# A change to a kernel

A Trainium2 kernel in raw Bass. Each change is traced through the code before it is run; then its result is given, and at the end why.

## The inputs

From the reference program:

~~~python
D_MODEL = 1024
BATCH = 1
SEQ = 256
DEPTH = 2
N_MEM = 256
RMS_EPS = 1e-6
MAX_POS_OFFSET = 1024
MASK_VALUE = -1e30
SSM_GROUPS = 32
SSM_GROUP_CH = 16
SSM_WIDTH = SSM_GROUPS * SSM_GROUP_CH
SSM_STATE = 64
MLA_HEADS = 8
MLA_Q_RANK = 512
MLA_KV_RANK = 256
MLA_NOPE = 64
MLA_ROPE = 32
MLA_V = 64
MLA_WIDTH = MLA_HEADS * MLA_V
ROPE_THETA = 10000.0
Q_BLOCK = 128
HG_HEADS = 4
HG_DK = 128
HG_DV = 128
HG_WIDTH = HG_HEADS * HG_DK
HG_CHUNK = 64
X_HEADS = 4
X_HEAD_DIM = 128
X_WIDTH = X_HEADS * X_HEAD_DIM
D_FF = -(-(8 * D_MODEL) // (3 * 256)) * 256
N_BRANCH = 3
IN_SPLITS = [SSM_WIDTH, MLA_Q_RANK, MLA_KV_RANK, MLA_ROPE,
             HG_HEADS * HG_DK, HG_HEADS * HG_DK, HG_HEADS * HG_DV, HG_HEADS * HG_DV,
             N_BRANCH * D_MODEL]
D_IN = sum(IN_SPLITS)
HEAD_DIM = 64
A_HEADS = 8
A_KV = 1
A_WINDOW = 128
A_QBLOCK = 128
B_HEADS = 8
B_KV = 2
CMP_LEN = 32
CMP_STRIDE = 16
CMP_HIDDEN = 256
SLC_LEN = 64
SLC_TOPN = 8
WIN_LEN = 512
B_QBLOCK = 128
C_HEADS = 16
def setup_inputs(seed=0):
    out = dict(first_inputs(seed))
    for name, value in second_inputs(seed + 1).items():
        if name != "x":
            out[name + "_2"] = value
    return out
def setup_inputs(seed=0):
    import zlib
    import numpy as np
    out = dict(_drawn_inputs(seed))
    spreads = {}
    factors = {'ssm_lam_re': 64.0,
     'ssm_lam_im': 3.712,
     'ssm_b_re': 5.275,
     'ssm_b_im': 5.169,
     'ssm_c_re': 5.256,
     'ssm_c_im': 5.194,
     'ssm_log_step': 3.943,
     'mla_q_norm': 8.0,
     'mla_kv_norm': 4.61,
     'norm_cross': 7.441,
     'norm_mem': 4.862,
     'b_ada_2': 8.0,
     'norm_g_2': 8.0,
     'a_sinks_2': 22.211,
     'cmp_pe_k_2': 8.0,
     'cmp_w1_k_2': 5.437,
     'cmp_w2_k_2': 5.116,
     'cmp_pe_v_2': 8.0,
     'final_g_2': 7.38}
    for name, (base, spread) in spreads.items():
        noise = np.random.default_rng([zlib.crc32(name.encode()), seed]).standard_normal(out[name].shape)
        drawn = base * np.exp(spread * noise) if base else spread * noise
        out[name] = __import__('jax').numpy.asarray(drawn.astype(out[name].dtype))
    for name, factor in factors.items():
        out[name] = (out[name] * factor).astype(out[name].dtype)
    return out
~~~

## The kernel

This version passes the check below. Parts that the changes do not touch are left out, as marked.

~~~python
from contextlib import ExitStack
import math
import numpy as np
import concourse.bass as bass
from concourse import mybir
F32 = mybir.dt.float32
I32 = mybir.dt.int32
U8 = mybir.dt.uint8
ALU = mybir.AluOpType
ACT = mybir.ActivationFunctionType
AXX = mybir.AxisListType.X
P = 128
S = 256
# ... lines 14 to 43 left out
HD = 64
# ... lines 45 to 49 left out
def shape_constants():
# ... lines 51 to 57 left out
    parts["steps"] = np.broadcast_to(np.arange(S), (P, S))
    parts["freq"] = np.broadcast_to((10000.0 ** (-(np.arange(P) % 16).astype(np.float32) / 16.0))[:, None], (P, 1))
# ... lines 60 to 73 left out
    parts["cos2"] = np.cos(ang)
    parts["sin2"] = np.sin(ang)
# ... lines 76 to 98 left out
class Jobs:
    def __init__(self, names, work_done, work_free, bank, first=0):
        self.at = {n: first + i for i, n in enumerate(names)}
# ... lines 102 to 127 left out
class Ring:
    def __init__(self, pieces, landed, done, ring):
        self.pieces, self.landed, self.done, self.ring = pieces, landed, done, ring
        self.at = {p[0]: i for i, p in enumerate(pieces)}
        assert len(self.at) == len(pieces)
    def load(self, sp, before):
        for n, (key, src, kt, cols, last_job, _) in enumerate(self.pieces):
# ... lines 135 to 169 left out
class Attention:
# ... lines 171 to 179 left out
    def pe(self, nc, pe, i):
# ... lines 181 to 199 left out
        if 0 <= i - LAG - 1 < len(self.u):
# ... lines 201 to 210 left out
            for s, v in enumerate(vs):
# ... lines 212 to 217 left out
    def act(self, nc, act, i):
        if i < len(self.u):
# ... lines 220 to 224 left out
            for t in range(TT):
                n = u["keys"][t]
                ins = nc.scalar.activation(self.probs[:, i % PROBS, t, 0:n], b[:, t * S:t * S + n], ACT.Exp,
                                           bias=self.stat(i, 1)[:, t:t + 1], scale=u["scale"],
# ... lines 229 to 240 left out
    def dve(self, nc, dve, link, i):
        if i < len(self.u):
# ... lines 243 to 248 left out
            scaled = u["scale"] == 1.0
# ... lines 250 to 258 left out
            if not scaled:
                link(ins)
                ins = nc.vector.tensor_scalar(self.stat(i, 1), most, -u["scale"], None, ALU.mult)
# ... lines 262 to 287 left out
PAIR_LAG = 2
class PairAttention:
    def __init__(self, units, jobs, ojobs, sems, psum, scratch, stats, ident, base=0):
# ... lines 291 to 294 left out
        self.steps = len(units) + PAIR_LAG + 1
# ... lines 296 to 298 left out
    def row(self, i, h, t, n):
        at = 768 * (i % (PAIR_LAG + 1)) + (128 * h if t == 0 else 256 + 256 * h)
# ... lines 301 to 311 left out
    def pe(self, nc, pe, i):
        if i < len(self.u):
# ... lines 314 to 317 left out
            for at, (q, k) in enumerate(u["parts"]):
# ... lines 319 to 325 left out
        if 0 <= i - PAIR_LAG < len(self.u):
            j = i - PAIR_LAG
# ... lines 328 to 340 left out
        if 0 <= i - PAIR_LAG - 1 < len(self.u):
            j = i - PAIR_LAG - 1
# ... lines 343 to 351 left out
            for s, v in enumerate(vs):
# ... lines 353 to 358 left out
    def act(self, nc, act, i):
# ... lines 360 to 373 left out
        if 0 <= i - PAIR_LAG < len(self.u):
            j = i - PAIR_LAG
# ... lines 376 to 383 left out
    def dve(self, nc, dve, link, i):
# ... lines 385 to 431 left out
        if 0 <= i - PAIR_LAG - 1 < len(self.u):
            u = self.u[i - PAIR_LAG - 1]
# ... lines 434 to 437 left out
def pair_masks(const):
    return [(lambda b: b.rearrange("p h (a k) -> p h a k", k=P)[:, :, 0:4:3, :],
             const("causal").unsqueeze(1).unsqueeze(1).broadcast_to([P, 2, 2, P]))]
def pair_jobs(units, fill=None):
    names = []
    for i in range(len(units) + PAIR_LAG + 1):
        if i < len(units):
            names += [f"{units[i]} scores {n}" for n in range(2)]
        if 0 <= i - PAIR_LAG < len(units):
            u = units[i - PAIR_LAG]
            names += [f"{u} turned {s}" for s in range(1 if u.endswith("cmp") else 2)]
        names += [x for x in (fill or {}).get(i, []) if not x.startswith(("silu", "part"))]
    return names
def tensor_helpers(nc, pe, jobs, ojobs, ring, m):
    ones, ident = m["const"]("ones"), m["const"]("ident")
# ... lines 453 to 461 left out
    def sum_squares_after(name, source, squares, before, summed, nth, outputs, between=None):
# ... lines 463 to 474 left out
    def transposed(name, pieces, c0, src, kt, widths=(P, P), ready=None, tile_ready=None,
# ... lines 476 to 481 left out
        for n, width in enumerate(widths):
# ... lines 483 to 491 left out
    def natural(name, pieces, src, kt, tiles, c0=0, width=512):
        b = jobs.begin(pe, name)
        w = [ring.arrived(pe, p) for p in pieces]
        for n, t in enumerate(tiles):
# ... lines 496 to 532 left out
def approximate_root(nc, dst, src, n, eps):
    return nc.scalar.activation(dst, src, ACT.Abs_reciprocal_sqrt, scale=1.0 / n, bias=eps)
def refine_root(V, link, total, r, t, n):
    link(V.scalar_tensor_tensor(out=t, in0=r, scalar=-0.5 / n, in1=r, op0=ALU.mult, op1=ALU.mult))
    link(V.scalar_tensor_tensor(out=t, in0=total, scalar=n * EPS, in1=t, op0=ALU.add, op1=ALU.mult))
    return V.scalar_tensor_tensor(out=r, in0=t, scalar=1.5, in1=r, op0=ALU.add, op1=ALU.mult)
# ... lines 539 to 545 left out
def causal_masks(const):
    return [(lambda b: b.rearrange("p (a k) -> p a k", k=P)[:, 0:4:3, :],
             const("causal").unsqueeze(1).broadcast_to([P, 2, P]))]
def attention_jobs(units, fill=None):
    names = []
    for i in range(len(units) + LAG + 1):
# ... lines 552 to 555 left out
        names += [x for x in (fill or {}).get(i, []) if not x.startswith(("silu", "part"))]
# ... lines 557 to 579 left out
def layer_plan(layer, before):
# ... lines 581 to 586 left out
    for n, m in enumerate(HG_STEPS):
# ... lines 588 to 600 left out
    names += ["mq rope", "mq0", "mq1", "krope swap", "mq swap", "mk0", "mk1", "mv0", "mv1"]
# ... lines 602 to 611 left out
def layer_o_plan(layer):
    names = ["square latents", "hg out 0", "hg out 1", "ssm out 0", "ssm out 1"] + [f"mla heads{c}" for c in range(4)]
    names += ["square xc", "mem heads0", "mem heads1", "square xf"]
# ... lines 615 to 620 left out
    def wide(key, w, c0, cols, last, of=layer):
        for h in range(2):
            piece(f"{key}.{h}", w, 4 * h, 4, c0, cols, last, of)
# ... lines 624 to 689 left out
def load_raw(eng, layer, a, m, raw_in):
    flag, braw, craw = m["flag"], m["braw"], m["craw"]
# ... lines 692 to 694 left out
    param(braw[:, 0], a["ssm_b_re"][layer].rearrange("(j g) p h -> (g p) j h", g=2))
    param(braw[:, 1], a["ssm_b_im"][layer].rearrange("(j g) p h -> (g p) j h", g=2))
    param(craw[:, 0], a["ssm_c_re"][layer].rearrange("(i g) h p -> (g h) i p", g=8))
    param(craw[:, 1], a["ssm_c_im"][layer].rearrange("(i g) h p -> (g h) i p", g=8))
def first_block_layer(nc, block, layer, a, m, sems, books):
# ... lines 700 to 707 left out
    const, ident, ones = m["const"], m["const"]("ident"), m["const"]("ones")
# ... lines 709 to 753 left out
    bT, cT, braw, craw, rows, srows = (m[n] for n in ("bT", "cT", "braw", "craw", "rows", "srows"))
# ... lines 755 to 760 left out
    step, log_r, turns, mod, absturns, rad, sin_, cos_ = (small(i) for i in range(8))
# ... lines 762 to 790 left out
    for c in range(MLA_H // 2):
# ... lines 792 to 794 left out
        mla_units.append(dict(
# ... lines 796 to 800 left out
            masks=pair_masks(const),
# ... lines 802 to 805 left out
    for h in range(X_H):
        mem_units.append(dict(
            name=X_UNITS[h], keys=(S, S), scale=1.0 / math.sqrt(128), halves=2,
# ... lines 809 to 819 left out
    def _(pe):
# ... lines 821 to 880 left out
        for n, part in enumerate(("re", "im")):
# ... lines 882 to 886 left out
        for n, part in enumerate(("re", "im")):
# ... lines 888 to 917 left out
        for n, level in enumerate(HG_STEPS):
# ... lines 919 to 974 left out
        def ssm_out(i):
# ... lines 976 to 978 left out
            for nth, (w, by, part) in enumerate(((0, 0, 0), (2, 1, 1), (1, 1, 0), (1, 0, 1))):
# ... lines 980 to 997 left out
        def queries(name, tiles, width, heads, c0):
            b = jobs.begin(pe, name)
            for i, tile in enumerate(tiles):
# ... lines 1001 to 1008 left out
        def swap16(name, x, width, after):
            b = jobs.begin(pe, name)
            jobs.evacuated(pe, after)
            close(nc.tensor.matmul(b[:, 0:width], const("swap16"), x, start=True, stop=True))
        pe.wait_ge(sig["latents_normed"], 6)
        queries("mq rope", (0, 1), ROPE, 4, NOPE)
# ... lines 1015 to 1017 left out
        swap16("mq swap", qR, 2 * S, "mq rope")
# ... lines 1019 to 1121 left out
        for u in range(FF_STEPS + DOWN_STEPS):
            down = u >= FF_STEPS
            for job, made in PRODUCTS.items():
                b = jobs.begin(pe, f"{job}{u}")
                for i, p in enumerate(made):
# ... lines 1127 to 1143 left out
    def _(act):
# ... lines 1145 to 1155 left out
        def copy(name, dst, width=2 * S, rows_=P, func=ACT.Copy, scale=1.0):
# ... lines 1157 to 1159 left out
            jobs.release(nc.scalar.activation(dst, b, func, scale=scale), name)
# ... lines 1161 to 1173 left out
        nc.scalar.activation(sin_, turns, ACT.Sin, scale=TWO_PI)
        nc.scalar.activation(cos_, absturns, ACT.Sin, scale=-TWO_PI, bias=m["halfpi"]).then_inc(sig["lam_ready"], 1)
# ... lines 1176 to 1178 left out
        def angles(n):
# ... lines 1180 to 1185 left out
            for i in range(4):
                th = turns[:, 4 * n + i:4 * n + i + 1]
                nc.scalar.activation(t[:, 1, i, :], const("steps"), ACT.Copy, scale=th)
                ins = nc.scalar.activation(t[:, 0, i, :], const("steps"), ACT.Identity, scale=th, bias=m["round"])
            ins.then_inc(sig["angles"], 1)
        def tables(n):
# ... lines 1192 to 1194 left out
            nc.scalar.activation(t[:, 0], t[:, 0], ACT.Sin, scale=-TWO_PI, bias=m["halfpi"])
            nc.scalar.activation(t[:, 1], t[:, 1], ACT.Sin, scale=-TWO_PI).then_inc(sig["tables"], 1)
# ... lines 1197 to 1227 left out
        jobs.release(nc.scalar.activation(cT[:, 2], b, ACT.Copy, scale=-1.0), "cT re")
# ... lines 1229 to 1241 left out
        for n in range(len(HG_STEPS)):
# ... lines 1243 to 1251 left out
            if n == 4:
                tables(0)
                if layer == 0:
                    act.wait_ge(sig["rope_angles"], 1)
                    link(nc.scalar.activation(m["rope_sin"][:, :], turning, ACT.Sin))
                    nc.scalar.activation(m["rope_cos"][:, :], whole_turn, ACT.Sin, scale=-1.0,
# ... lines 1258 to 1286 left out
        copy("mq rope", qR, scale=1.0 / math.sqrt(QK))
        for n in range(2):
            copy(f"mq{n}", qN[:, 2 * n:2 * n + 2, :], scale=1.0 / math.sqrt(QK))
# ... lines 1290 to 1327 left out
        def tail_squares(c):
# ... lines 1329 to 1333 left out
            if layer:
                act.wait_ge(next_sig["par_ready"], 1)
                for k in (2 * c, 2 * c + 1):
                    ins = nc.scalar.activation(gained_square(k), xT[:, k, :], ACT.Square, scale=nfinal(k))
# ... lines 1338 to 1351 left out
    def _(pool):
# ... lines 1353 to 1355 left out
        nc.gpsimd.tensor_copy(srows.rearrange("j (g p) -> j g p", g=2),
                              m["steps_in"].unsqueeze(2).broadcast_to([NPAIR, 2, 64])).then_inc(sig["steps_spread"], 1)
# ... lines 1358 to 1364 left out
        for c, sign in enumerate((1.0, -1.0)):
            for g, half in enumerate(("even", "odd")):
                dst = Cm[c].rearrange("p (i g n) -> p i g n", i=4, g=2)[:, :, g, :]
                ins = nc.gpsimd.tensor_scalar(dst, craw[:, c], const(half), sign, ALU.mult, ALU.mult)
# ... lines 1369 to 1375 left out
    def _(dve):
        link = Chain(dve, dve_step)
        V = nc.vector
# ... lines 1379 to 1418 left out
        def rope_angles():
# ... lines 1420 to 1424 left out
            link(V.tensor_scalar(ang, pos, const("freq"), None, ALU.mult))
# ... lines 1426 to 1444 left out
        link(V.scalar_tensor_tensor(out=turns, in0=lim, scalar=1.0 / TWO_PI, in1=step, op0=ALU.mult, op1=ALU.mult))
        link(V.tensor_scalar(mod, turns, ROUND, ROUND, ALU.add, ALU.subtract))
        link(V.tensor_tensor(turns, turns, mod, ALU.subtract))
        V.scalar_tensor_tensor(out=absturns, in0=turns, scalar=-1.0, in1=turns, op0=ALU.mult,
# ... lines 1449 to 1468 left out
        cb = [c.unsqueeze(2).broadcast_to([P, NPAIR, 16]) for c in (cre, cim)]
        V.tensor_tensor(tb[0], braw[:, 0], cb[0], ALU.mult)
        V.tensor_tensor(tb[1], braw[:, 1], cb[1], ALU.mult)
        V.tensor_tensor(tb[2], braw[:, 1], cb[0], ALU.mult)
        link(V.tensor_tensor(tb[3], braw[:, 0], cb[1], ALU.mult))
        for c, op in enumerate((ALU.subtract, ALU.add)):
# ... lines 1475 to 1494 left out
        if layer == 0:
# ... lines 1496 to 1500 left out
            link(V.tensor_tensor(memT, memT, rstd[:, S:2 * S].unsqueeze(1).broadcast_to([P, KT, S]), ALU.mult))
# ... lines 1502 to 1521 left out
        def exponents(n):
            level = HG_STEPS[n]
            e = E[n % 2]
            if level == "128":
                c4 = cum.rearrange("p (h c) n -> p h c n", c=4)
                e4 = e.rearrange("p (h c n) -> p h c n", h=HG_H, c=4)
                end = [c4[:, :, c, CHUNK:CHUNK + 1].broadcast_to([P, HG_H, CHUNK]) for c in range(4)]
# ... lines 1529 to 1533 left out
                V.tensor_tensor(e4[:, :, 0, :], tot.unsqueeze(2).broadcast_to([P, HG_H, CHUNK]), run[0],
# ... lines 1535 to 1537 left out
            if mm == CHUNK:
                c2 = cum.rearrange("p (n two) c -> p n two c", two=2)
                key, qry = c2[:, :, 0, 1:CHUNK + 1], c2[:, :, 1, 1:CHUNK + 1]
                mid_k = c2[:, :, 0, CHUNK:CHUNK + 1].broadcast_to([P, 8, CHUNK])
                mid_q = c2[:, :, 1, 0:1].broadcast_to([P, 8, CHUNK])
                e3 = e.rearrange("p (n two c) -> p n two c", two=2, c=CHUNK)
                dk, dq = e3[:, :, 0, :], e3[:, :, 1, :]
            else:
# ... lines 1546 to 1548 left out
                mid = v[:, :, :, 0, mm - 1:mm].broadcast_to([P, 16, blocks, mm])
# ... lines 1550 to 1564 left out
        def gather(n):
# ... lines 1566 to 1571 left out
            mask = m["levels"][:, li * P:(li + 1) * P].unsqueeze(1).broadcast_to([P, HG_H, P])
            for t, dst in enumerate((A0[:, :, 0:P], A1)):
# ... lines 1574 to 1614 left out
        def scan(p):
            j = 2 * p
            tb = tab[(p // 2) % 2]
            cos_b, sin_b = (tb[:, c, j % 4:j % 4 + 2, :].unsqueeze(2).broadcast_to([P, 2, 2, S]) for c in range(2))
# ... lines 1619 to 1629 left out
            for i in range(2):
                r = rad[:, j + i:j + i + 1].broadcast_to([P, S])
# ... lines 1632 to 1658 left out
        def rope(name, x):
            n = x.shape[1]
            b = jobs.full(dve, name)[:, 0:n * S].rearrange("p (n t) -> p n t", t=S)
            cs, sn = (m[c][:, :].unsqueeze(1).broadcast_to([P, n, S]) for c in ("rope_cos", "rope_sin"))
            sw = swapped[:, 0:n * S].rearrange("p (n t) -> p n t", t=S)
            V.tensor_tensor(sw, b, sn, ALU.mult)
            jobs.release(V.tensor_tensor(x, x, cs, ALU.mult), name)
            jobs.evacuated(dve, name)
            link(V.tensor_tensor(x, x, sw, ALU.add))
        if layer == 0:
            dve.wait_ge(sig["rope_tables"], 1)
        rope("krope swap", krope.unsqueeze(1))
        rope("mq swap", qR)
# ... lines 1672 to 1693 left out
        def residual(prefix, before=None):
# ... lines 1695 to 1734 left out
        def mix_tokens():
            t = [[hT[:, 4 * half:4 * half + 4, n * P:(n + 1) * P] for n in range(2)] for half in range(2)]
            dve.wait_ge(sig["normed"], 3 * KT)
            for i, (x, y) in enumerate(((t[0][1], t[0][0]), (t[1][1], mixed[0]), (t[1][1], t[0][1]),
# ... lines 1739 to 1788 left out
            link(V.tensor_tensor(ffT[:, 2 * u:2 * u + 2, :].rearrange("p m (n t) -> p m n t", n=2), whole[:, 0],
                                 whole[:, 1], ALU.mult))
            dve.sem_inc(sig["ff_ready"], 1)
            if u in (4, 8):
                mix_down_tokens(u // 4 - 1, range(4))
            if u < 3:
                ada_store(V, dve, link, m, ojobs, *ADA_GAP[layer][u])
        mix_down_tokens(2, (1, 2, 3))
        for u in range(FF_STEPS, FF_STEPS + DOWN_STEPS):
            mix_down(u, (3,))
            c = 2 * (u - FF_STEPS)
            x = [[xT[:, c + m_, n * P:(n + 1) * P] for n in range(2)] for m_ in range(2)]
            def add(to, what):
                return V.tensor_tensor(to, to, what, ALU.add)
            dve.wait_ge(sig["parts_copied"], u + 1)
            b = jobs.full(dve, f"a{u}")
            link(add(x[0][0], one[:, 0:P]))
            jobs.release(add(x[0][0], b[:, S:S + P]), f"a{u}")
            b = jobs.full(dve, f"b{u}")
            link(V.tensor_tensor(two[:, 0:P], one[:, 0:P], b[:, 0:P], ALU.add))
            jobs.release(V.tensor_tensor(four[:, 0:P], two[:, 0:P], b[:, S:S + P], ALU.add), f"b{u}")
            if u + 1 < FF_STEPS + DOWN_STEPS:
                mix_down(u + 1, (0, 1))
            jobs.evacuated(dve, f"b{u}")
            add(x[0][1], four[:, 0:P])
            link(add(x[1][1], four[:, 0:P]))
            link(add(x[1][0], two[:, 0:P]))
            b = jobs.full(dve, f"c{u}")
            add(x[1][1], b[:, 0:P])
            link(add(x[1][0], b[:, 0:P]))
            jobs.release(add(x[1][0], b[:, S:S + P]), f"c{u}")
            if u + 1 < FF_STEPS + DOWN_STEPS:
                mix_down(u + 1, (2,))
            if u == FF_STEPS + 1:
                if layer == 0:
                    params("next params", m["par"][1], next_sig["par_ready"])
                    norm_memory(later_mem, 1, next_sig["mem_normed"])
                else:
                    b = jobs.full(dve, "next params")
                    jobs.release(V.tensor_copy(m["par2"][:, 0:NROWS2], b[:, 0:NROWS2]), "next params")
                    jobs.evacuated(dve, "next params")
                    dve.sem_inc(next_sig["par_ready"], 1)
            if u == FF_STEPS + DOWN_STEPS - 1:
                add_squares(V, dve, link, next_sig["squares"], next_sig["summed"], lambda c: hT[:, 2 * c:2 * c + 2, :], 0)
                if layer:
                    add_squares(V, dve, link, next_sig["gained"], next_sig["gained_summed"], m["gained_pair"], 0)
            b = jobs.full(dve, f"d{u}")
            jobs.release(add(x[0][1], b[:, 0:P]), f"d{u}")
            for job in "acd":
                jobs.evacuated(dve, f"{job}{u}")
            dve.sem_inc(sig["down_added"], 1)
A_UNITS = [f"a{c}" for c in range(4)]
B_UNITS = [f"b{c} {branch}" for c in range(4) for branch in ("slc", "win", "cmp")]
AB_UNITS = A_UNITS + B_UNITS
C_UNITS = [f"c{c}" for c in range(8)]
AB_FILL = {0: ["kvc"], 1: ["ks", "vs"], 2: ["k swap0", "kw swap", "qb0"], 3: ["qb swap0", "hidden k"],
# ... lines 1845 to 1856 stand in the diff
SECOND_O += [f"b heads{c}" for c in range(3)] + ["ada13 turned", "b heads3", "square 2"]
SECOND_O += [f"ada1{n} turned" for n in (4, 5)] + [f"c heads{c}" for c in range(8)] + ["square 3"]
ROWS2 = {}
for _name, _n in (("nfinal", 8), ("ng0", 8), ("ng1", 8), ("final", 8), ("pe_k", 16), ("pe_v", 16)):
    ROWS2[_name] = (sum(n for _, n in ROWS2.values()), _n)
NROWS2 = sum(n for _, n in ROWS2.values())
def second_plan():
    names = ["ada10", "square 0", "square 1", "ada11", "ada12", "qa0", "qa1", "ka", "va", "qa swap0", "qa swap1", "ka swap"]
    names += ["kw", "vw"] + pair_jobs(AB_UNITS, AB_FILL)
    names += [f"even out{c}" for c in range(4)]
    names += ["ada14", "ada15", ] + ODD_FIRST
    names += pair_jobs(C_UNITS, C_FILL)
    names += [f"odd out{c}" for c in range(4)] + [f"final{n}" for n in range(4)]
    return names
def second_pieces(a):
    out = []
    def piece(key, w, k0, kt, c0, cols, last, of=0):
        source = [w[of, k0 * P:(k0 + kt) * P, c0:c0 + cols].rearrange("(k p) n -> p k n", p=P)]
        out.append((key, source, kt, cols, last, 1))
    def wide(key, w, c0, cols, last, of=0):
        for h in range(2):
            piece(f"{key}.{h}", w, 4 * h, 4, c0, cols, last, of)
    def ada(n):
        wide(f"ada1{n}", a["w_ada_2"], 512 * n, 512, f"ada1{n}", 1)
    for n in range(3):
        ada(n)
    w = a["w_in_even_2"]
    wide("qa", w, E_QA, 512, "qa1")
    wide("kva", w, E_KA, 128, "va")
    wide("kvwg", w, E_KW, 280, "vw")
    wide("kvcs", w, E_KC, 512, "vs")
    wide("qb", w, E_QB, 512, "qb1")
    for x in "kv":
        for n in range(2):
            piece(f"w1{x}.{n}", a[f"cmp_w1_{x}_2"], 8 * n, 8, 0, CMP_H, f"hidden {x}")
    wide("zb", w, E_ZB, 512, "zb3")
    wide("za", w, E_ZA, 512, "za3")
    ada(3)
    for n in range(2):
        wide(f"even out{n}", a["w_out_even_2"], 512 * n, 512, f"even out{2 * n + 1}")
    for n in (4, 5):
        ada(n)
    w = a["w_in_odd_2"]
    def seven(key, w, c0):
        for h in range(2):
            piece(f"{key}.{h}", w, 4 * h, 4, c0, 512, f"{key.upper()} {'cd'[h]}")
# ... lines 1903 to 1911 stand in the diff
        wide(f"odd out{n}", a["w_out_odd_2"], 512 * n, 512, f"odd out{2 * n + 1}")
    return out
NPARAM2 = len(ROWS2)
def load_second_params(eng, a, m, param_in):
    rows = m["rows2"]
    def param(dst, src):
        eng.dma_start(dst, src).then_inc(param_in, 16)
    def row(name, src):
        at, n = ROWS2[name]
        param(rows[at:at + n, :], src)
    vec = "(a p) -> a p"
    row("nfinal", a["norm_final"].rearrange(vec, p=P))
    row("ng0", a["norm_g_2"][0].rearrange(vec, p=P))
    row("ng1", a["norm_g_2"][1].rearrange(vec, p=P))
    row("final", a["final_g_2"].rearrange(vec, p=P))
    row("pe_k", a["cmp_pe_k_2"][0].rearrange("(m l) d -> m (l d)", l=2))
    row("pe_v", a["cmp_pe_v_2"][0].rearrange("(m l) d -> m (l d)", l=2))
def second_block(nc, block, a, m, sems, books, out):
    shared = sems["shared"]
    dve_step, act_step = shared["dve_step"], shared["act_step"]
    negmax_ready, rows_ready = shared["negmax_ready"], shared["rows_ready"]
    sig = sems["named"][DEPTH]
    psum = m["psum"]
    jobs, ojobs, ring = books[DEPTH]
    ojobs_before = books[DEPTH - 1][1]
    const, ident, ones = m["const"], m["const"]("ident"), m["const"]("ones")
    xT, hT, par, rstd, rows, ada = m["xT"], m["hT"], m["par2"], m["rstd"], m["rows2"], m["ada"]
    G, QKr, SCR = m["G"], m["QK"], m["SCR"]
    probs, turned = m["probs"], m["turned"]
    qa, qb, z = m["ql"], m["uT"], m["memT"]
    sq = QKr[:, 2048:4096].rearrange("p (k t) -> p k t", t=S)
    gained_sq = QKr[:, 0:2048].rearrange("p (k t) -> p k t", t=S)
    swapped = SCR[:, 0:512].rearrange("p (n t) -> p n t", t=S)
    second_sum = m["newton"][:, S:2 * S]
    raw = QKr[:, 0:1024].rearrange("p (n t) -> p n t", t=S)
    vc = QKr[:, 1024:1280]
    kS = G[:, 0:512].rearrange("p (g t) -> p g t", t=S)
    kW = G[:, 512:1024].rearrange("p (g t) -> p g t", t=S)
    kA = G[:, 1024:1280]
    vS = G[:, 1280:1792].rearrange("p (t g n) -> p t g n", t=TT, g=2)
    vW = G[:, 1792:2304].rearrange("p (t g n) -> p t g n", t=TT, g=2)
    vA = G[:, 2304:2560].rearrange("p (t n) -> p t n", t=TT)
    gl = G[:, 2560:2608].rearrange("p (t n) -> p t n", t=TT)
    KK = [G[:, 2624 + 512 * i:3136 + 512 * i].rearrange("p (g t) -> p g t", t=S) for i in range(2)]
    U = [G[:, 3648 + 480 * i:4128 + 480 * i].rearrange("p (m g c) -> p m g c", m=16, g=2) for i in range(2)]
    hid = [G[:, 4608 + 60 * i:4668 + 60 * i].rearrange("p (h n) -> p h n", h=2) for i in range(2)]
    w2 = [G[:, 4736 + 256 * i:4992 + 256 * i].rearrange("p (h n) -> p h n", h=2) for i in range(2)]
    kC = G[:, 5248:5278]
    vC = G[0:CMP_N, 5280:5536].rearrange("p (g n) -> p g n", g=2)
    sinks = G[:, 5536:5544]
    minus_sinks = G[:, 5544:5552]
    hidden = [G[0:2 * CMP_N, 5552 + 256 * i:5808 + 256 * i] for i in range(2)]
    gs, both = m["small"][:, 0:16], m["small"][:, 16:24]
    qO = QKr[:, 0:2048].rearrange("p (k t) -> p k t", t=S)
    kO = QKr[:, 2048:4096].rearrange("p (k t) -> p k t", t=S)
# ... lines 1967 to 1979 left out
    c_out = G[:, 2048:3584].rearrange("p (k t) -> p k t", t=S)
# ... lines 1981 to 1984 left out
    causal = pair_masks(const)
    scale = HD ** -0.5
# ... lines 1987 to 2002 left out
    a_units = [unit(A_UNITS[c], c, qa, kA, causal + [(lambda b: b[:, :, S:S + P],
                                                      const("window").unsqueeze(1).broadcast_to([P, 2, P]))],
                    [vA[:, s, :] for s in range(TT)], (f"a heads{c}", True, True), raw_store(a_out, c),
                    wait=roped(1, "va"), sink=lambda h, c=c: sinks[:, 2 * c + h:2 * c + h + 1],
                    floor=minus_sinks[:, 2 * c:2 * c + 2].unsqueeze(2).broadcast_to([P, 2, TT])) for c in range(4)]
    b_units = []
    cmpmask = const("cmpmask").rearrange("p (t n) -> p t n", t=TT).unsqueeze(1).broadcast_to([P, 2, TT, CMP_N])
    for c in range(4):
        g = c // 2
        for i, (k, v) in enumerate(((kS[:, g, :], [vS[:, s, g, :] for s in range(TT)]),
# ... lines 2013 to 2021 left out
    c_units = [unit(C_UNITS[c], c, qO, kO[:, c, :], causal, [vO[:, s, c * P:(c + 1) * P] for s in range(TT)],
                    (f"c heads{c}", True, True), raw_store(c_out, c) if c in RAW else stored(0, c),
                    wait=roped(5 + c // 2),
                    v_wait=lambda pe, c=c: pe.wait_ge(sig["seven_made"], SEVENS.index(f"V{c // 4}") + 1))
# ... lines 2026 to 2041 left out
    def _(pe):
# ... lines 2043 to 2046 left out
        def wide(key):
            return [f"{key}.0", f"{key}.1"]
        def swap(name, src, width, after, rows_=P):
# ... lines 2050 to 2052 left out
            close(nc.tensor.matmul(b[:, 0:width], const("swap32"), src, start=True, stop=True))
# ... lines 2054 to 2102 left out
        def out_part(prefix, c, tiles, tile_done):
# ... lines 2104 to 2108 left out
            for n, c0 in enumerate(pair(c)):
# ... lines 2110 to 2116 left out
        def even_tile(k):
            pe.wait_ge(sig["gated"], 1) if k < 4 else ojobs.evacuated(pe, f"b heads{k - 4}")
        def odd_tile(k):
            if k in RAW:
                pe.wait_ge(sig["gated"], 3 if k >= 4 else 2)
            else:
                ojobs.evacuated(pe, f"c heads{k}")
        def ab_fill(i):
            for name in AB_FILL.get(i, []):
                n = int(name[-1]) if name[-1].isdigit() else None
                if name.startswith("silu"):
# ... lines 2128 to 2164 left out
        def last_output(prefix, name, before, nth, between=None):
# ... lines 2166 to 2170 left out
        def seven_job(name):
# ... lines 2172 to 2174 left out
            u = SEVENS.index(key)
            for i, p in enumerate(PRODUCTS[job]):
# ... lines 2177 to 2203 left out
        def odd_job(name):
# ... lines 2205 to 2208 left out
            if "swap" in name:
                x, t = (qO, "q") if name[0] == "q" else (kO, "k")
                if f"{t}{n}" in jobs.at:
                    jobs.evacuated(pe, f"{t}{n}")
                else:
                    pe.wait_ge(sig["seven_made"], SEVENS.index(f"{t.upper()}{n // 2}") + 1)
# ... lines 2215 to 2222 left out
        for i in range(att_c.steps):
            att_c.pe(nc, pe, i)
            for name in C_FILL.get(i, []):
                if name.startswith("part"):
                    out_part("odd", int(name[-1]), range(4), odd_tile)
                elif not name.startswith("silu"):
# ... lines 2229 to 2239 left out
    def _(act):
        link = Chain(act, act_step)
        def copy(name, dst, c0=0, width=2 * S, rows_=P, func=ACT.Copy, last=True, scale=1.0):
# ... lines 2243 to 2245 left out
            ins = nc.scalar.activation(dst, b, func, scale=scale)
# ... lines 2247 to 2268 left out
        for n in range(2):
            copy(f"qa{n}", qa[:, 2 * n:2 * n + 2, :], scale=scale)
# ... lines 2271 to 2286 left out
        def silu(x):
            at, names = SILU[x]
            if isinstance(names, str):
                act.wait_ge(sig["seven_made"], SEVENS.index(names) + 1)
# ... lines 2291 to 2293 left out
            nc.scalar.activation(z[:, at:at + 4, :], z[:, at:at + 4, :], ACT.Silu).then_inc(sig["silu"], 1)
        def ab_fill(i):
            for name in AB_FILL.get(i, []):
# ... lines 2297 to 2299 left out
                if name.startswith("silu"):
                    silu(name[-1])
# ... lines 2302 to 2310 left out
                elif name.startswith("qb"):
                    copy(name, qb[:, 2 * n:2 * n + 2, :], scale=scale)
# ... lines 2313 to 2329 left out
        def odd_copy(name):
            if name[0].isupper():
                key, job = name.split()
                u = SEVENS.index(key)
                if job == "a":
                    b = jobs.full(act, name)
                    if u:
                        jobs.evacuated(act, f"{SEVENS[u - 1]} b")
# ... lines 2338 to 2340 left out
            if name[0] == "q":
                copy(name, qO[:, 2 * n:2 * n + 2, :], scale=scale)
# ... lines 2343 to 2347 left out
        for i in range(att_c.steps):
            att_c.act(nc, act, i)
            for name in C_FILL.get(i, []):
                if name.startswith("silu"):
                    silu(name[-1])
                elif "swap" not in name and not name.startswith("part"):
                    odd_copy(name)
        square(3)
        for n in range(4):
            copy(f"final{n}", o_nat[:, n // 2, 512 * (n % 2):512 * (n % 2) + 512])
    @block.vector
    def _(dve):
        link = Chain(dve, dve_step)
        V = nc.vector
        def gains(n):
            link(V.tensor_scalar(gs[:, 8 * n:8 * n + 8], ada[:, 24 * n + 8:24 * n + 16], 1.0, None, ALU.add))
            link(V.tensor_tensor(gs[:, 8 * n:8 * n + 8], gs[:, 8 * n:8 * n + 8], col(f"ng{n}", 0, 8), ALU.mult))
        gains(0)
        link(V.tensor_tensor(both, gs[:, 0:8], col("nfinal", 0, 8), ALU.mult))
        def scaled(gain, dst, signal, r, after=None):
            for k in range(KT):
                ins = V.scalar_tensor_tensor(out=dst[:, k, :], in0=xT[:, k, :], scalar=gain(k), in1=r,
                                             op0=ALU.mult, op1=ALU.mult)
                ins.then_inc(signal, 1)
                if after and k:
                    after(k - 1)
            if after:
                after(KT - 1)
        def refined(n, book):
            b = book.full(dve, f"square {n}")
            dve.wait_ge(sig["root"], n + 1)
            book.release(refine_root(V, link, b[:, 0:S], rstd[:, 0:S], m["newton"][:, 0:S], D), f"square {n}")
            book.evacuated(dve, f"square {n}")
        def modulated(layer, r, gains):
            def shifted(k):
                shift = ada[:, 24 * layer + k:24 * layer + k + 1]
                dve.wait_ge(sig["scaled"], KT * layer + k + 1)
                V.tensor_scalar(hT[:, k, :], hT[:, k, :], shift, None, ALU.add).then_inc(sig["normed"], 1)
            scaled(lambda k: gains[:, k:k + 1], hT, sig["scaled"], r, shifted)
        def residual(prefix, layer, before):
            for c in range(4):
                if c == 3:
                    add_squares(V, dve, link, sig["squares"], sig["summed"], lambda c: sq[:, 2 * c:2 * c + 2, :], before)
                b = jobs.full(dve, f"{prefix}{c}")
                for i in range(2):
                    k = 2 * c + i
                    ins = V.scalar_tensor_tensor(out=xT[:, k, :], in0=b[:, i * S:(i + 1) * S],
                                                 scalar=ada[:, 24 * layer + 16 + k:24 * layer + 17 + k],
                                                 in1=xT[:, k, :], op0=ALU.mult, op1=ALU.add)
                jobs.release(ins, f"{prefix}{c}")
            jobs.evacuated(dve, f"{prefix}3")
        refined(0, jobs)
        r2 = m["newton"][:, 0:S]
        link(V.tensor_tensor(r2, rstd[:, 0:S], rstd[:, 0:S], ALU.mult))
        b = jobs.full(dve, "square 1")
        jobs.release(V.tensor_tensor(second_sum, b[:, 0:S], r2, ALU.mult), "square 1")
        jobs.evacuated(dve, "square 1")
        V.memset(raw[64:P, 3, :], 0.0).then_inc(sig["small_ready"], 1)
        dve.sem_inc(sig["second_sum"], 1)
        dve.wait_ge(sig["root"], 2)
        link(refine_root(V, link, second_sum, rstd[:, S:2 * S], r2, D))
# ... lines 2409 to 2418 stand in the diff
            jobs.evacuated(dve, name)
            link(V.tensor_tensor(x, x, sw, ALU.add))
        def both_halves(dst, src):
            for half in range(2):
                at = slice(64 * half, 64 * half + 64)
                for g in range(2):
                    ins = V.tensor_copy(dst[at, g, :], src[64 * g:64 * g + 64, :])
            link(ins)
        def roped():
            dve.sem_inc(sig["rope_done"], 1)
        def windows(n):
            jobs.evacuated(dve, "kvc")
            src = (raw[:, 0, :], vc)[n]
            for g in range(2):
                V.tensor_copy(KK[n][0:64, g, :], src[64 * g:64 * g + 64, :])
                ins = V.tensor_copy(KK[n][64:P, g, 0:S - 1], src[64 * g:64 * g + 64, 1:S])
            link(V.memset(KK[n][64:P, :, S - 1:S], 0.0))
            v = KK[n].rearrange("p g (c m two) -> p m g c two", m=8, two=2)
            for mh in range(2):
                pe_ = col("pe_k" if n == 0 else "pe_v", 8 * mh, 8).unsqueeze(2).unsqueeze(3)
                ins = V.tensor_tensor(U[n][:, 8 * mh:8 * mh + 8, :, :], v[:, :, :, mh:mh + CMP_N, 0],
                                      pe_.broadcast_to([P, 8, 2, CMP_N]), ALU.add)
            ins.then_inc(sig["windows"], 1)
        def gated(dst, src, silus, *stores):
            for name in stores:
                ojobs.evacuated(dve, name)
            dve.wait_ge(sig["silu"], silus)
            V.tensor_tensor(dst, dst, src, ALU.mult).then_inc(sig["gated"], 1)
        for c in range(2):
            rope(f"qa swap{c}", qa[:, 2 * c:2 * c + 2, :])
        rope("ka swap", raw[:, 3:4, :])
        for half in range(2):
            ins = V.tensor_copy(kA[64 * half:64 * half + 64, :], raw[0:64, 3, :])
        link(ins)
        roped()
        dve.wait_ge(sig["small_in"], 16 * 5)
        link(V.tensor_scalar(minus_sinks, sinks, -1.0, None, ALU.mult))
        for n in range(3):
            ada_store(V, dve, link, m, ojobs, 1, n)
        for i in range(att_ab.steps):
            if i == 6 + PAIR_LAG + 1:
                dve.wait_ge(sig["silu"], 1)
            att_ab.dve(nc, dve, link, i)
            if i == 2:
                rope("k swap0", raw[:, 0:2, :])
                windows(0)
                both_halves(kS, raw[:, 1, :])
                rope("kw swap", raw[:, 2:3, :])
                both_halves(kW, raw[:, 2, :])
                jobs.evacuated(dve, "vw")
                roped()
                windows(1)
            if i in (3, 6):
                c = (3, 6).index(i)
                rope(f"qb swap{c}", qb[:, 2 * c:2 * c + 2, :])
                roped()
            if i == 15:
                ada_store(V, dve, link, m, ojobs, 1, 3)
                gains(1)
                gated(z[:, 0:4, :], a_out, 2, *(f"a heads{c}" for c in range(4)))
        dve.wait_ge(sig["x_normed"], KT)
        residual("even out", 0, 4)
        def mix_weights(u, which):
            if u == len(SEVENS):
                return
            key = SEVENS[u].lower()
# ... lines 2485 to 2488 left out
                x, y, op = ((q[1][0], q[1][1], ALU.add), (sums[0], q[0][0], ALU.subtract),
                            (q[0][0], q[1][0], ALU.subtract), (q[0][1], sums[1], ALU.subtract))[i]
                link(V.tensor_tensor(sums[i], x, y, op))
                dve.sem_inc(sig["weights_mixed"], 1)
        def mix_tokens():
            t = [[hT[:, 4 * half:4 * half + 4, n * P:(n + 1) * P] for n in range(2)] for half in range(2)]
            dve.wait_ge(sig["normed"], 2 * KT)
            for i, (x, y) in enumerate(((t[0][1], t[0][0]), (t[1][1], mixed[0]), (t[1][1], t[0][1]),
                                        (t[1][0], mixed[1]))):
                link(V.tensor_tensor(mixed[i], x, y, ALU.subtract))
                dve.sem_inc(sig["tokens_mixed"], 1)
        def by_two(x):
            return x.rearrange("p (g t) -> p g t", g=2)
        def seven_store(name):
            key, job = name.split()
            u, h = SEVENS.index(key), int(key[1])
            if key[0] == "V":
                def to(m_, n):
                    return by_two(vO[:, n, 512 * h + 256 * m_:512 * h + 256 * m_ + 256])
            else:
                whole = {"Q": qO, "K": kO, "Z": z}[key[0]][:, 4 * h:4 * h + 4, :]
                def to(m_, n):
                    return whole.rearrange("p (g m) (n t) -> p g m n t", m=2, n=2)[:, :, m_, n, :]
            b = jobs.full(dve, name)
            first, second = b[:, 0:S], b[:, S:2 * S]
            if job == "a":
                dve.wait_ge(sig["parts_copied"], u + 1)
                jobs.release(V.tensor_tensor(to(0, 0), by_two(one), by_two(second), ALU.add), name)
            elif job == "b":
                link(V.tensor_tensor(two, one, first, ALU.add))
                jobs.release(V.tensor_tensor(four, two, second, ALU.add), name)
                mix_weights(u + 1, (0, 1))
                jobs.evacuated(dve, name)
            elif job == "c":
                V.tensor_tensor(to(1, 1), by_two(four), by_two(first), ALU.add)
                link(V.tensor_tensor(three, two, first, ALU.add))
                jobs.release(V.tensor_tensor(to(1, 0), by_two(three), by_two(second), ALU.add), name)
                mix_weights(u + 1, (2,))
            else:
                jobs.release(V.tensor_tensor(to(0, 1), by_two(four), by_two(first), ALU.add), name)
                for x in "acd":
                    jobs.evacuated(dve, f"{key} {x}")
                dve.sem_inc(sig["seven_made"], 1)
                mix_weights(u + 1, (3,))
        refined(2, ojobs)
        modulated(1, rstd[:, 0:S], gs[:, 8:16])
        mix_tokens()
        mix_weights(0, range(4))
        for name in ODD_FIRST:
            if name[0].isupper():
                seven_store(name)
            elif name == "q swap0":
                rope(name, qO[:, 0:2, :])
            elif name == "ko swap0":
                rope(name, kO[:, 0:2, :])
                roped()
        for n in (4, 5):
            ada_store(V, dve, link, m, ojobs, 1, n)
        for i in range(att_c.steps):
            if i == 1 + PAIR_LAG + 1:
                dve.wait_ge(sig["silu"], 3)
            if i == 6 + PAIR_LAG + 1:
                dve.wait_ge(sig["silu"], 4)
            att_c.dve(nc, dve, link, i)
            for name in C_FILL.get(i, []):
                if name[0].isupper():
                    seven_store(name)
# ... lines 2556 to 2567 stand in the diff
        refined(3, ojobs)
        scaled(lambda k: col("final", k), hT, sig["normed"], rstd[:, 0:S])
def load_weights(nc, block, a, m, sems, ring):
    first, second = sems["named"][0], sems["named"][DEPTH]
    half_const = CONST_AT["ones"][1]
    @block.sync
    def _(sp):
        def put(dst, src, signal):
            sp.dma_start(dst, src).then_inc(signal, 16)
        def input_in(name, dst):
            for half in range(2):
                at = slice(half * D // 2, (half + 1) * D // 2)
                put(dst[:, :, at], a[name][0, :, at].rearrange("(t p) n -> p t n", p=P), first[f"{name}_in{half}"])
        def memory_in():
            input_in("mem", m["G"][:, 0:2048].rearrange("p (t n) -> p t n", t=TT))
            put(m["const_tile"][:, half_const:], a["c_const"][:, half_const:], first["const_in"])
            load_raw(sp, 0, a, m, first["raw_in"])
        def tables_in():
            put(m["vm"][:, :, :].rearrange("p t n -> p (t n)"), a["c_levels"], first["levels_in"])
            put(m["kv"][:, 0, :].bitcast(I32), a["positions"][0].partition_broadcast(P), first["positions_in"])
            load_second_params(sp, a, m, second["rows_in"])
        def next_layer():
            sp.wait_ge(first["hg_gated"], 1)
            load_rows(sp, 1, a, m, sems["named"][1]["rows_in"])
            load_raw(sp, 1, a, m, sems["named"][1]["raw_in"])
        def small_params():
            put(m["sinks"], a["a_sinks_2"][0].partition_broadcast(P), second["small_in"])
            for n, x in enumerate("kv"):
                for half in range(2):
                    put(m["w2"][n][:, :, 64 * half:64 * half + 64],
                        a[f"cmp_w2_{x}_2"][0].rearrange("(h p) n -> p h n", p=P), second["small_in"])
        put(m["const_tile"][:, 0:half_const], a["c_const"][:, 0:half_const], first["ident_in"])
        input_in("x", m["QK"][:, 0:2048].rearrange("p (t n) -> p t n", t=TT))
        load_rows(sp, 0, a, m, first["rows_in"])
        ring.load(sp, {"0 hq.0": memory_in, "0 ql.0": tables_in, "0 glu gate.0": next_layer, "2 qb.0": small_params})
def build(nc, a, out):
    with ExitStack() as ctx:
        def sb(name, shape, dt=F32):
            return ctx.enter_context(nc.sbuf_tensor(name, shape, dt))
        def sem(name):
            return ctx.enter_context(nc.semaphore(name))
        m = {}
        m["const_tile"] = sb("const", [P, NCONST])[:, :]
        m["levels"] = sb("levels", [P, 8 * P], U8)[:, :]
        m["reset"] = sb("reset", [P, 4 * (CHUNK + 1)])[:, :]
        m["const"] = lambda name: m["const_tile"][:, CONST_AT[name][0]:CONST_AT[name][1]]
        m["ring"] = sb("ring", [P, RING, 2048])
        for name in ("xT", "hT", "memT"):
            m[name] = sb(name, [P, KT, S])[:, :, :]
        m["G"] = sb("G", [P, 6176])
        m["QK"] = sb("QK", [P, 4096])
        m["SCR"] = sb("SCR", [P, 5120])
        m["par"] = [sb(f"par{n}", [P, NROWS + NPAIR]) for n in range(DEPTH)]
        m["c_wide"] = sb("c_wide", [P, KT, 32])[:, :, :]
        m["ada"] = sb("ada", [P, 48])[:, :]
        m["rows"] = sb("rows", [P, P])
# ... lines 2624 to 2637 left out
        m["pair_scratch"] = (m["SCR"][:, 2560:2560 + 768 * (PAIR_LAG + 1)], m["SCR"][:, 512:2048])
# ... lines 2639 to 2649 left out
        m["braw"] = sb("braw", [P, 2, NPAIR, 16])
# ... lines 2651 to 2672 left out
        books, pieces, before, o_before = [], [], 0, 0
        for stage, (plan, o_plan) in enumerate(plans()):
# ... lines 2675 to 2681 left out
        for stage, book in enumerate(books):
# ... lines 2683 to 2689 left out
    out, before = [], 0
# ... lines 2691 to 2717 left out
~~~

## The check

Each version is built for the chip and then run in the instruction-level simulator with its race detector on. The run must end, and the outputs must be finite and agree with the reference within bounds. A version can fail by a data race, a semaphore race, a deadlock, NaN or inf, wrong values, a read of memory that it has not written, or a refusal by the build. The simulator fills memory that was never written with NaN and refuses most reads of bytes that still belong to an earlier tile. The race detector takes semaphore waits and drains, with what follows from them, as order. Queue order serves between TensorE's matmuls and transposes, except in the row-tile case below; on another engine it does not order a compute instruction's write after an earlier compute instruction's read, whatever the distance. It also counts as data races, when nothing orders them, two engines on one PSUM bank and 32-partition quadrant, reads included; two matmuls from different row tiles of one tiling mode into one bank and quadrant; and two Pool instructions in which different Q7 cores both read or both write the same 16 partitions, the cores being counted from each operand's start partition. A wait on an engine's compute instruction covers its earlier compute instructions. Most reads of SBUF or PSUM bytes last written under another tensor's name are refused, padding included.

## Change 1, to the kernel above

~~~diff
--- before.py
+++ after.py
@@ -1845,12 +1845,12 @@
            4: ["hidden v", "hidden k turned"], 5: ["hidden v turned", "qb1", "k cmp", "v cmp"], 6: ["qb swap1", "zb0"],
            7: ["zb1", "zb2"], 8: ["zb3", "silu b"], 9: ["za0"], 10: ["za1"], 12: ["za2"], 13: ["ada13"], 14: ["za3", "silu a"], 15: ["part ada13"],
            16: ["part 0", "part 1"], 17: ["part 2"]}
-C_FILL = {0: ["q1", "k1"], 1: ["q swap1", "ko swap1", "Z0 a", "Z0 b"], 2: ["q2", "Z0 c"],
-          3: ["k2", "q swap2", "ko swap2", "Z0 d", "silu c"], 4: ["q3", "V1 a", "V1 b"],
-          5: ["k3", "q swap3", "ko swap3", "V1 c", "V1 d"], 6: ["Z1 a", "Z1 b"], 7: ["Z1 c", "Z1 d", "silu d"],
+C_FILL = {0: ["q1", "k1"], 1: ["q swap1", "ko swap1", "Q1 a", "Q1 b"], 2: ["Q1 c", "Q1 d", "K1 a"],
+          3: ["K1 b", "q swap2", "q swap3", "K1 c", "K1 d", "ko swap2"], 4: ["ko swap3", "Z0 a", "Z0 b", "Z0 c", "Z0 d", "silu c"],
+          5: ["V1 a", "V1 b", "V1 c"], 6: ["V1 d", "Z1 a", "Z1 b"], 7: ["Z1 c", "Z1 d", "silu d"],
           8: ["part 0", "part 1"], 9: ["part 2"]}
-SEVENS = ["V0", "Z0", "V1", "Z1"]
-RAW = {0: 0, 4: 4, 5: 5}
+SEVENS = ["V0", "Q1", "K1", "Z0", "V1", "Z1"]
+RAW = {0: 0, 1: 1, 4: 4, 5: 5}
 ODD_FIRST = ["q0", "k0", "q swap0", "V0 a", "V0 b", "ko swap0", "V0 c", "V0 d"]
 SILU = {"a": (0, ["za0", "za1", "za2", "za3"]), "b": (4, ["zb0", "zb1", "zb2", "zb3"]), "c": (0, "Z0"), "d": (4, "Z1")}
 SECOND_O = [f"ada1{n} turned" for n in range(3)] + [f"a heads{c}" for c in range(4)]
@@ -1903,9 +1903,9 @@
     wide("q0", w, 0, 512, "q1")
     wide("k0", w, 1024, 512, "k1")
     seven("v0", w, 2048)
+    seven("q1", w, 512)
+    seven("k1", w, 1536)
     seven("z0", w, 3072)
-    wide("q1", w, 512, 512, "q3")
-    wide("k1", w, 1536, 512, "k3")
     seven("v1", w, 2560)
     seven("z1", w, 3584)
     for n in range(2):
@@ -2409,10 +2409,13 @@
         link(V.tensor_tensor(r2, rstd[:, 0:S], rstd[:, S:2 * S], ALU.mult))
         modulated(0, r2, both)
         scaled(lambda k: col("nfinal", k), xT, sig["x_normed"], rstd[:, 0:S])
-        def rope(name, x):
+        scaled_turns = [m["braw"][:, i].rearrange("p j h -> p (j h)") for i in range(2)]
+        for i, c in enumerate(("cos2", "sin2")):
+            V.tensor_scalar(scaled_turns[i], const(c), scale, None, ALU.mult)
+        def rope(name, x, turns=None):
             n = x.shape[1]
             b = jobs.full(dve, name)[:, 0:n * S].rearrange("p (n t) -> p n t", t=S)
-            cs, sn = (const(c).unsqueeze(1).broadcast_to([P, n, S]) for c in ("cos2", "sin2"))
+            cs, sn = (c.unsqueeze(1).broadcast_to([P, n, S]) for c in turns or (const("cos2"), const("sin2")))
             sw = swapped[:, 0:n, :]
             V.tensor_tensor(sw, b, sn, ALU.mult)
             jobs.release(V.tensor_tensor(x, x, cs, ALU.mult), name)
@@ -2556,12 +2559,12 @@
                 elif "swap" in name:
                     n = int(name[-1])
                     if name[0] == "q":
-                        rope(name, qO[:, 2 * n:2 * n + 2, :])
+                        rope(name, qO[:, 2 * n:2 * n + 2, :], scaled_turns if n >= 2 else None)
                     else:
                         rope(name, kO[:, 2 * n:2 * n + 2, :])
                         roped()
             if i == 5:
-                gated(z[:, 0, :], c_out[:, 0, :], 3, "c heads0")
+                gated(z[:, 0:2, :], c_out[:, 0:2, :], 3, "c heads0", "c heads1")
             if i == 8:
                 gated(z[:, 4:6, :], c_out[:, 4:6, :], 4, "c heads4", "c heads5")
         residual("odd out", 1, 8)
~~~

### Trace

1. The diff, hunk by hunk.
- Plan tables: `C_FILL` drops the jobs q2, k2, q3 and k3 and gains "Q1 a".."Q1 d" and "K1 a".."K1 d". The Z0 and V1 jobs move later, and "silu c" moves from entry 3 to entry 4. `SEVENS` grows from four keys to six. `RAW` gains `1: 1`.
- Pieces: q1 and k1 go from `wide` to `seven`, and are loaded before z0.
- DVE `rope`: an optional `turns` argument, plus two new tables `scaled_turns` in `m["braw"]`, holding cos2 and sin2 times `scale`.
- DVE loop over `att_c`: q swaps with n >= 2 use the scaled tables. The gate at `i == 5` covers z tiles 0 and 1 and waits for "c heads0" and "c heads1".

2. New table operands. `braw` is `[P, 2, NPAIR, 16]`, so one part is NPAIR * 16 columns. SSM_GROUPS is 32, and the load splits groups as `(j g)` with g=2, so NPAIR is 16 and a part is 256 columns, which equals S. `V.tensor_scalar(scaled_turns[i], const(c), scale, None, ALU.mult)` reads SBUF fp32 and writes SBUF fp32, legal on VectorE. `braw` belongs to its own tensor, and its last printed readers are the layer products `tb[0]..tb[3]` on DVE, long before. No memory is read before it is written: the tables are written ahead of the `att_ab` loop and first read in C_FILL entry 3.

3. Does unscaled Q1 give wrong scores? `copy(name, qO..., scale=scale)` used to scale q2 and q3. `seven_store` for "Q" writes `qO[:, 4:8, :]` unscaled. Rope then computes x*cs + swap(x)*sn with both tables multiplied by `scale`, and linearity gives the same scaled result for tiles 4..7. Tiles 0..3 still get the copy's scale and the plain tables. The numbers agree.

4. `SEVENS` indices: V0 0, Q1 1, K1 2, Z0 3, V1 4, Z1 5. On PE, "q swap2" finds no `q2` in `jobs.at`, so it waits for `seven_made` >= index("Q1")+1 = 2. "ko swap2" waits for 3. DVE increments `seven_made` at "Q1 d" (entry 2) and "K1 d" (entry 3, before "ko swap2"), so both values are reachable. Piece order v0, q1, k1, z0, v1, z1 follows the job order.

5. `rope_done`. The value reaches 4 after the two qb swaps, 5 at ko swap0, 6 at ko swap1 (entry 1), 7 at ko swap2 (entry 3) and 8 at ko swap3 (entry 4). Units need 5 + c//2: c=2 needs 6 at step 2, c=4 needs 7 at step 4, and c=6 needs 8 at step 6. Each is issued in an earlier entry, with its q swaps before it.

6. `vO`, second half. Unit 4 multiplies by V at step 4 + PAIR_LAG + 1 = 7, waiting for `seven_made` >= 5. "V1 d" stands in entry 6, so this wait is met if DVE gets there.

7. The silu chain, since Z0 moved. Increments of `sig["silu"]` come in program order: silu b makes 1, silu a makes 2, silu c makes 3, silu d makes 4. For "c", `SILU["c"]` names "Z0", so ACT executes `act.wait_ge(sig["seven_made"], SEVENS.index(names) + 1)`, now a wait for 4. The fourth increment is DVE's `dve.sem_inc(sig["seven_made"], 1)` in the "d" branch of "Z0 d", which sits in entry 4.

8. Which DVE waits ask for silu 3? The gate at `i == 5` does, after entry 5. Another stands at the head of the loop:
`if i == 1 + PAIR_LAG + 1: dve.wait_ge(sig["silu"], 3)`.
With PAIR_LAG = 2 that is i = 4. It stands between the last two hunks, whose offsets (the one at 2409 grows by 3, 2556 to 2559) leave it unchanged. It served unit 1's gated store at step 4, but unit 1 is now in `RAW`.

9. Running DVE by hand.
- i = 0: `att_c.dve`; entry 0 is q1 and k1, with no store on DVE.
- i = 1: q swap1, ko swap1, "Q1 a", "Q1 b".
- i = 2: "Q1 c", "Q1 d", giving `seven_made` = 2; then "K1 a".
- i = 3: "K1 b", the swaps, "K1 c", "K1 d", giving 3; then ko swap2.
- i = 4: the head waits for silu >= 3, before `att_c.dve(4)` and before any store of entry 4.

At that point silu is 2. The third increment needs `seven_made` = 4, which needs "Z0 a".."Z0 d" on the DVE queue behind this very wait. Could another instruction supply either count? Every printed increment of `seven_made` is on DVE in `seven_store`, and the only printed increment of silu is in `silu`, whose next call in ACT's order is "c". Neither can move.

10. The old version met the same wait: "Z0 d" was in entry 3 with "silu c" and Z0 at index 1, so ACT needed `seven_made` = 2 and DVE had issued it before i = 4. Moving Z0 into entry 4 turns a satisfiable wait into a cycle: DVE waits for ACT's silu c, and ACT waits for DVE's Z0.

11. Remaining places. The second head wait, i = 6 + 3 = 9 for silu 4, is sound by itself: "Z1 d" and "silu d" are in entry 7. The widened gate at `i == 5` waits for the stores of heads0 (step 3) and heads1 (step 4), also sound by itself. K1's "b" and "c" have two q ropes between them while `two` and `four` are live; ODD_FIRST has the same shape, "V0 b", "ko swap0", "V0 c". The locations of `one`, `two` and `four` are left out and are not guessed at.

12. Weighing. Values, shapes and the other counts hold in the printed lines. The wait at i = 4 cannot be met on any schedule, because its producer depends on later work of the same in-order queue. No earlier race shows in the printed lines. The run is expected to stop with DVE held on silu >= 3, ACT on `seven_made` >= 4, and PE stalled behind them.

Verdict before the run: it deadlocks (chance of passing: 3 in 100).

### Result

The version deadlocked.

~~~text
DeadlockException: Deadlock detected!
simulate(): machine quiescent with 15 timeline(s) still parked — deadlock:
  Core 0: ACT waits for DVE, DVE waits for ACT.
  Core 0: ACT is stuck at I-12520 (Activation, kernel.py:370): negmax_ready (Sem121) is 36 and must be >= 37. DVE I-13336 (TensorReduce, kernel.py:404) would add 1, but comes 3 instructions after I-13332, where DVE is stuck; 3 more instructions would add to it.
  Core 0: DVE is stuck at I-13332 (EventSemaphore, just before kernel.py:391): silu_2 (Sem252) is 2 and must be >= 3. ACT I-12532 (Activation, kernel.py:2294) would add 1, but comes 9 instructions after I-12520, where ACT is stuck; 1 more instruction would add to it.
  Core 0: SP is stuck at I-609 (DMACopy, kernel.py:141): jobs_done (Sem116) is 547 and must be >= 549. PE I-1
~~~

## Trying a fix

Steps 8 to 10 found this. DVE I-13332, wanting `silu_2` 3 against 2, is the head wait at i = 4; ACT I-12532 at line 2294 would add 1. With unit 1 in `RAW`, unit 2's store at step 5 is the first to need it: `2 + PAIR_LAG + 1`. The SP line is cut.

~~~diff
--- before.py
+++ after.py
@@ -2549,5 +2549,5 @@
             ada_store(V, dve, link, m, ojobs, 1, n)
         for i in range(att_c.steps):
-            if i == 1 + PAIR_LAG + 1:
+            if i == 2 + PAIR_LAG + 1:
                 dve.wait_ge(sig["silu"], 3)
             if i == 6 + PAIR_LAG + 1:
~~~

DVE now runs entry 4 through "Z0 d", so `seven_made` reaches 4, "silu c" runs on ACT, and the wait at i = 5 is met before unit 2's store. Units 0 and 1 store raw and are gated after step 5. Risks are second faults that the deadlock hid: `c_out` tile 1 may overlap something live in a left-out line, or `braw` may still have an unordered reader. The printed counts agree, which outweighs these. Chance of passing: 85 in 100.

The patched version passed the check.

The pass confirms the cause and that no race or wrong value was hiding behind the deadlock; the patched version was not run on a chip. The patch cures the fault: the wait moves to the trip of its first user, and neither the change nor an overlap is given up. That unit 2's store needs silu 3 rests on `stored`, which is left out. The printed lines show no other fault.

## Why change 1 failed

An in-order queue cannot pass a wait whose producer depends on work behind it in that same queue. The rule comes from each engine's program order. A chip would hang too (not run): ScalarE and VectorE queues are strict FIFO by the Trainium skill's page "PSUM — Partial Sum Buffer".

The trace in hindsight. The forecast was right, and steps 8 and 9 decided it. One false step: step 12, "ACT on `seven_made` >= 4"; ACT was parked earlier, on negmax_ready at 36 needing 37, at a softmax instruction of its attention step. Step 10's "ACT waits for DVE's Z0" is a true dependency further down the queue, but not the wait met first. The pass of the patched version settles for the checker step 11's doubt about the left-out places of `one`, `two` and `four`, and the scaled tables of steps 2 and 3. Step 12's "PE stalled behind them" is not shown by the printed part of the message.

To carry over. When jobs move to a later entry of a fill list, recheck each wait keyed to a loop index: the waiting engine's own instructions that the producer depends on must come before it in that engine's order, including those needed by what the producing engine runs first in that trip.
